# A change to a kernel

A Trainium2 kernel in raw Bass. Each change is traced through the code before it is run; then its result is given, and at the end why.

## The inputs

From the reference program:

~~~python
D_MODEL = 1024
BATCH = 1
SEQ = 256
DEPTH = 2
HEAD_DIM = 64
HG_HEADS = 4
HG_WIDTH = HG_HEADS * HEAD_DIM
HG_CHUNK = 64
ATT_HEADS = 8
ATT_KV_HEADS = 2
ATT_WIDTH = ATT_HEADS * HEAD_DIM
ATT_KV_WIDTH = ATT_KV_HEADS * HEAD_DIM
WINDOW = 128
ROPE_THETA = 10000.0
SG_GROUPS = 4
SG_WIDTH = SG_GROUPS * HEAD_DIM
SG_CHUNK = 128
MIX_WIDTH = HG_WIDTH + ATT_WIDTH + SG_WIDTH
IN_SPLITS = (HG_WIDTH, HG_WIDTH, HG_WIDTH, HG_WIDTH,
             ATT_WIDTH, ATT_KV_WIDTH, ATT_KV_WIDTH,
             SG_WIDTH, SG_WIDTH)
IN_WIDTH = sum(IN_SPLITS)
D_FF = 2816
PLE_DIM = 256
N_NORMS = 8
EPS = 1e-6
MASK_VALUE = -1e30
LB_FLOOR = 1e-30
N_META = 16
N_A_LAYERS = DEPTH // 2
N_B_LAYERS = DEPTH - N_A_LAYERS
CONV_W = 3
N_HEADS = 8
QK_NOPE_DIM = 128
QK_ROPE_DIM = 64
V_DIM = 128
Q_RANK = 384
KV_RANK = 256
Q_BLOCK = 128
N_GROUPS = 8
EXPERTS_PER_GROUP = 8
N_EXPERTS = N_GROUPS * EXPERTS_PER_GROUP
TOP_K_IN_GROUP = 2
D_EXPERT = 256
EXPERT_BLOCK = 128
NORM_EPS = 1e-6
def setup_inputs(seed=0):
    out = dict(first_inputs(seed))
    for name, value in second_inputs(seed + 1).items():
        if name != "x":
            out[name + "_2"] = value
    return out
def setup_inputs(seed=0):
    import zlib
    import numpy as np
    out = dict(_drawn_inputs(seed))
    spreads = {}
    factors = {'attn_sinks': 4.041,
     'norm_mix_g_2': 3.59,
     'norm_ffn_g_2': 3.805,
     'kv_norm_g_2': 8.0,
     'ckv_norm_g_2': 8.0,
     'cq_norm_g_2': 8.0,
     'final_norm_g_2': 2.827}
    for name, (base, spread) in spreads.items():
        noise = np.random.default_rng([zlib.crc32(name.encode()), seed]).standard_normal(out[name].shape)
        drawn = base * np.exp(spread * noise) if base else spread * noise
        out[name] = __import__('jax').numpy.asarray(drawn.astype(out[name].dtype))
    for name, factor in factors.items():
        out[name] = (out[name] * factor).astype(out[name].dtype)
    return out
~~~

## The kernel

This version passes the check below. Parts that the changes do not touch are left out, as marked.

~~~python
from contextlib import ExitStack
import numpy as np
import concourse.bass as bass
from concourse import mybir
F32 = mybir.dt.float32
I32 = mybir.dt.int32
ALU = mybir.AluOpType
ACT = mybir.ActivationFunctionType
AX = mybir.AxisListType
P = 128
D = 1024
KD = D // P
SEQ = 256
DEPTH = 2
META = 16
# ... lines 16 to 24 left out
LN_FLOOR = float(np.log(np.float32(1e-30)))
NG = 8
NE = 64
BLK = 32
TOPK = 2
GROUP = SLOTS
MAX_BLOCKS = NE + (T2 * TOPK) // BLK
MAX_GROUPS = -(-MAX_BLOCKS // GROUP)
# ... lines 33 to 39 left out
C2 = float(np.float32(TWO_PI - C1))
C3 = float(np.float32(TWO_PI - C1 - np.float64(np.float32(C2))))
ROUND = 1.5 * 2.0 ** 23
LEVELS = [64, 32, 16, 8, 4, 2, 1, 0]
def const_table():
# ... lines 45 to 53 left out
    put("ident", (p == c))
    put("ones", np.ones((P, P)))
# ... lines 56 to 60 left out
    first, parts, first_n, n = parts, [], n, 0
# ... lines 62 to 64 left out
    put("iota", np.broadcast_to(c, (P, P)))
    put("block_starts", np.broadcast_to(BLK * (1 + np.arange(8))[None], (P, 8)))
    put("valid", np.concatenate([np.ones((P, 2)), (p < META)], 1))
    put("fold", (p % 32 == c[:, :META]))
    second, parts, second_n, n = parts, first, n, first_n
# ... lines 70 to 72 left out
    first, parts, first_n, n = parts, second, n, second_n
    pos = [np.arange(P) + META, np.arange(P) + META + P, np.minimum(np.arange(P), META - 1)]
    ang = np.stack([q.astype(np.float32)[:, None] * inv2[None] for q in pos], 1).astype(np.float32)
    put("cos2", np.cos(ang.astype(np.float64)).reshape(P, -1))
    put("sin2", np.sin(ang.astype(np.float64)).reshape(P, -1))
    second, parts, n = parts, first, first_n
# ... lines 79 to 85 left out
    put("levels", np.concatenate(masks, 1))
    put("minus_half", np.full((P, 8), -0.5))
    return np.concatenate(parts, 1), np.concatenate(second, 1), at
CONSTS, CONSTS2, CONST_AT = const_table()
NCONST = CONSTS.shape[1]
NCONST2 = CONSTS2.shape[1]
SECOND = ("causal0", "causal1", "causal2", "iota", "block_starts", "valid", "fold", "cos2", "sin2")
ROWS2 = ["norm_mix_g_2", "norm_ffn_g_2", "kv_norm_g_2", "ckv_norm_g_2", "cq_norm_g_2", "conv_w_2",
         "hgrn_lb_logits"]
def expert_parts(gate, up, down):
    layers, experts = gate.shape[:2]
    gu = np.stack([w.reshape(layers, experts, P, 2, 4, 256) for w in (gate, up)], 5)
    gu = gu.transpose(0, 1, 3, 2, 4, 5, 6).reshape(layers, experts, 2, P, PART)
    dn = down.reshape(layers, experts, 2, P, D).transpose(0, 1, 3, 2, 4).reshape(layers, experts, 1, P, PART)
    return np.ascontiguousarray(np.concatenate([gu, dn], 2))
def w_out_rows(w):
    heads = w[:, 256:768].reshape(DEPTH, 2, 4, HD, D).transpose(0, 2, 1, 3, 4).reshape(DEPTH, 512, D)
    return np.ascontiguousarray(np.concatenate([w[:, 0:256], heads, w[:, 768:1024]], 1))
def row_starts(shapes):
    at, n = {}, 0
    for name in ROWS2:
        at[name] = n
# ... lines 108 to 113 stand in the diff
        self.small_loaded = sem("small_loaded")
        self.h_loaded = sem("h_loaded")
        self.gl_ready = sem("gl_ready")
        self.h_half = sem("h_half")
        self.h_turned = sem("h_turned")
        self.xT_act = sem("xT_act")
        self.xT_vec = sem("xT_vec")
        self.h_sq = sem("h_sq")
        self.diag_ready = sem("diag_ready")
        self.r_done = sem("r_done")
        self.y_done = sem("y_done")
        self.y_sq = sem("y_sq")
        self.gate_scaled = sem("gate_scaled")
        self.rows_loaded = sem("rows_loaded")
        self.pad = sem("pad")
        self.h_upd = sem("h_upd")
# ... lines 130 to 202 left out
class MoeSemaphores:
    def __init__(self, sem):
        self.router_loaded = sem("router_loaded")
        self.pe_step = sem("pe_step")
        self.vec_step = sem("vec_step")
        self.act_step = sem("act_step")
        self.routed = sem("routed")
        self.onehot_ready = sem("onehot_ready")
# ... lines 211 to 215 left out
        self.hidden = sem("hidden")
# ... lines 217 to 221 left out
        self.added = sem("added")
def build(nc, A, out):
    ctx = ExitStack()
    with ctx:
        def sb(name, shape, dt=F32):
            return ctx.enter_context(nc.sbuf_tensor(name, shape, dt))
        S = Semaphores(lambda name: ctx.enter_context(nc.semaphore(name)))
# ... lines 229 to 235 left out
        const = sb("const", [P, NCONST])
# ... lines 237 to 240 left out
        arena = sb("arena", [P, ARENA])
        PS = ctx.enter_context(nc.psum_tensor("PS", [P, 8, 512], F32))
# ... lines 243 to 245 left out
        def cst(name):
            o, n = CONST_AT[name]
            return const2[:, o:o + n] if name in SECOND else const[:, o:o + n]
        ident = cst("ident")
# ... lines 250 to 260 left out
        posi = small[:, 106:108].bitcast(I32)
# ... lines 262 to 277 left out
        def take(at, shape):
            n = int(np.prod(shape))
            assert at + n <= ARENA, (at, shape)
            v = arena[:, at:at + n]
            if len(shape) == 2:
                v = v.rearrange("p (a b) -> p a b", a=shape[0])
            elif len(shape) == 3:
                v = v.rearrange("p (a b c) -> p a b c", a=shape[0], b=shape[1])
            elif len(shape) == 4:
                v = v.rearrange("p (a b c d) -> p a b c d", a=shape[0], b=shape[1], c=shape[2])
            return v
# ... lines 289 to 307 left out
        rprod = arena[:, 11264:12288]
# ... lines 309 to 332 left out
        def cols(name, n, first=0):
            return gT2[:, G2[name] + first:G2[name] + first + n]
        def several(name, n):
            return [[ctx.enter_context(nc.semaphore(f"moe{i}_{name}{j}")) for j in range(n)] for i in range(DEPTH)]
        slot_free = several("slot_free", SLOTS)
        gu_loaded, gu_used = several("gu_loaded", 2), several("gu_used", 2)
        HALF = KD // 2
        M = [MoeSemaphores(lambda name: ctx.enter_context(nc.semaphore(f"moe{i}_{name}"))) for i in range(DEPTH)]
        cb = take(0, [2, 2, T2])
        zp = take(1088, [2, T2 + 2])
        cy = take(1636, [2, T2])
        convT = take(2180, [KD, T2])
        rb3, rb3sq = arena[:, 4400:4400 + T2], arena[:, 4672:4672 + T2]
        diag3 = take(4944, [3, P])
        strips = take(5400, [2, 512])
        wr = take(11400, [KD, NG + NE])
        gk = arena[:, 11976:11984]
        lg2 = take(576, [3, NG + NE])
# ... lines 351 to 367 stand in the diff
        hid2 = arena[:, 5680:5936]
        hidT = take(5936, [2, P])
        ysb = arena[:, 6704:7728]
        weightsT = arena[:, 7728:7728 + T2]
        weights_, weights1 = take(8000, [3, P]), take(8400, [3, P])
        wgt = {i: arena[:, 10800 + 4 * i:10803 + 4 * i] for i in range(2)}
        lat = take(0, [3, KV_RANK + ROPE2 + Q_RANK])
        ckvT = take(2112, [2, T2])
        cqT = take(2656, [3, T2])
        krT = arena[:, 3472:3472 + T2]
        qrT = take(3744, [NH2 // 2, T2])
        val = take(4832, [3, NH2 * P])
        qr = take(7904, [3, NH2 * ROPE2])
        qro = take(9440, [3, NH2 * ROPE2])
        kro = take(10976, [3, 2, ROPE2])
        knT, qnT = xT2, xT
# ... lines 384 to 388 left out
        def mla_weights(sp, groups):
# ... lines 390 to 392 left out
            for half in range(2):
                sp.wait_ge(gu_used[0][half], groups * GROUP)
# ... lines 395 to 415 left out
        def mla_pe(pe, turn):
# ... lines 417 to 430 left out
            for t in range(3):
                w = META if t == 2 else P
                for bank, c0 in ((3, 0), (4, P), (5, 320), (6, 320 + P), (7, 320 + 2 * P)):
                    nc.tensor.transpose(PS[:, bank, xcol(t)], lat[0:w, t, c0:c0 + P], ident[0:w, 0:w])
                last = nc.tensor.transpose(PS[:, 0, xcol(t)], kro[0:w, t].rearrange("p a b -> p (a b)"), ident[0:w, 0:w])
# ... lines 436 to 469 left out
            for pair in range(NH2 // 2):
                b = bank_of(n)
                for t in range(3):
                    w = META if t == 2 else P
                    last = nc.tensor.transpose(PS[:, b, xcol(t)], qro[0:w, t, pair * P:(pair + 1) * P], ident[0:w, 0:w])
# ... lines 475 to 492 left out
            def outputs(s):
# ... lines 494 to 496 left out
                for i in range(4):
                    for c in pieces:
                        ck = META if c == 2 else P
                        last = nc.tensor.transpose(PS[0:ck, b + i, c * P:c * P + w], prob[s % 2][0:w, i, xcol(c)], ident[0:w, 0:w])
# ... lines 501 to 518 left out
        def mla_act(act):
# ... lines 520 to 567 left out
            act.dma_start(rows[:, 3, :], A["final_norm_g_2"].unsqueeze(0).to_broadcast([P, D])).then_inc(S.final_loaded, 16)
        def mla_vec(dve, rstd, turned):
            v_, settle = nc.vector, dve.drain
            kv_gain = cols("kv_norm_g_2", 8)
            for u, (t, n) in enumerate(((0, 0), (0, 1), (1, 0), (1, 1))):
                dve.wait_ge(S.h2_turned, H2_TURNED[2] + u + 1)
                v_.tensor_tensor(xT2[:, 4 * n:4 * n + 4, xcol(t)], PS[:, 4 + u, :].rearrange("p (k w) -> p k w", w=P),
                                 kv_gain[:, 4 * n:4 * n + 4].unsqueeze(2).to_broadcast([P, 4, P]), ALU.mult).then_inc(S.h2T_vec, 1)
# ... lines 576 to 584 left out
            def rotate(w, ts, x, heads, out, scratch):
                nt = ts.stop - ts.start
                cs, sn = [cst(n).rearrange("p (t d) -> p t d", d=32)[0:w, ts].unsqueeze(2).to_broadcast([w, nt, heads, 32])
# ... lines 588 to 594 left out
                for e, (a, b, op) in enumerate([(pr[0], pr[1], ALU.subtract), (pr[2], pr[3], ALU.add)]):
                    o = out(e)
                    if o.shape[2] != heads:
                        a, b = a.to_broadcast([w, nt, o.shape[2], 32]), b.to_broadcast([w, nt, o.shape[2], 32])
# ... lines 599 to 626 left out
            def masked(s):
# ... lines 628 to 631 left out
                v_.scalar_tensor_tensor(pv, PS[0:w, b:b + 4, 0:nk], (P + ROPE2) ** -0.5,
                                        cst(f"causal{t}")[0:w, 0:nk].unsqueeze(1).to_broadcast([w, 4, nk]), ALU.mult, ALU.add)
                settle()
                v_.tensor_reduce(smax[0:w, b:b + 4], pv, AX.X, ALU.max)
# ... lines 636 to 638 left out
            for s, (t, hf) in enumerate(STEPS):
# ... lines 640 to 645 left out
                v_.tensor_tensor(xn[0:w, t, hf * 512:(hf + 1) * 512].rearrange("p (h e) -> p h e", e=P),
                                 PS[0:w, b, :].rearrange("p (h e) -> p h e", e=P),
                                 srden[0:w, b:b + 4].unsqueeze(2).to_broadcast([w, 4, P]), ALU.mult).then_inc(S.mla_out, 1)
# ... lines 649 to 662 left out
        def experts(sp, i):
# ... lines 664 to 666 left out
            def gate_up(e, j, half):
                part(e, j, half).then_inc(gu_loaded[i][half], 16)
            def down(e, j):
                part(e, j, 2).then_inc(M[i].dn_loaded, 16)
            for half in range(2):
                for j in range(GROUP):
                    if half == 0:
                        sp.wait_ge(slot_free[i][j], 1)
                    gate_up(slice(j, j + 1), j, half)
            for j in range(GROUP):
                down(slice(j, j + 1), j)
            sp.wait_ge(M[i].routed, 1)
            groups = sp.value_load(ng[0:1, 0:1], min_val=NE // GROUP, max_val=MAX_GROUPS)
            with sp.Fori(1, groups) as g:
                es = [sp.value_load(eid[0:1, bass.ds(g * GROUP + j, 1)], min_val=0, max_val=NE - 1) for j in range(GROUP)]
                for half in range(2):
                    sp.wait_ge(gu_used[i][half], g * GROUP)
                    for j in range(GROUP):
                        gate_up(bass.ds(es[j], 1), j, half)
# ... lines 686 to 705 left out
        def h2_square(b, half_at, t, n):
            act = nc.scalar
            if half_at is not None:
# ... lines 709 to 711 left out
        def meta_copied(dve, b, turned_at, bank, outs):
            dve.wait_ge(S.h2_turned, H2_TURNED[b] + turned_at)
            for dst, gain in outs:
                last = nc.vector.tensor_tensor(dst[:, :, 0:META], PS[:, bank, 0:KD * META].rearrange("p (k w) -> p k w", w=META),
                                               gain.unsqueeze(2).to_broadcast([P, KD, META]), ALU.mult)
            last.then_inc(S.h2T_vec, 1)
        def last_quarter(dve, b, turned_at, gain):
            dve.wait_ge(S.h2_turned, H2_TURNED[b] + turned_at)
            nc.vector.tensor_tensor(xT[:, 4:8, xcol(1)], PS[:, 3, :].rearrange("p (k w) -> p k w", w=P),
                                    gain[:, 4:8].unsqueeze(2).to_broadcast([P, 4, P]), ALU.mult).then_inc(S.h2T_vec, 1)
# ... lines 722 to 725 left out
        def h2_turn(b, t, n, bank, half_at):
# ... lines 727 to 729 left out
            if t == 2:
                for k in range(KD):
                    last = pe.transpose(PS[:, bank, k * META:(k + 1) * META], h[0:META, 2, k * P:(k + 1) * P], ident[0:META, 0:META])
            else:
                for k in range(4):
                    last = pe.transpose(PS[:, bank, k * P:(k + 1) * P], h[:, t, (4 * n + k) * P:(4 * n + k + 1) * P], ident)
            last.then_inc(S.h2_turned, 1)
        def out_projection(pe, i, src, slots):
# ... lines 738 to 744 left out
            def logits(t, ks=range(KD)):
                r = META if t == 2 else P
                for k in ks:
                    last = mm(PS[0:r, 4, t * (NG + NE):(t + 1) * (NG + NE)], lhsT=xT[:, k, xcol(t)], rhs=wr[:, k, :],
# ... lines 749 to 767 left out
            for n in range(2):
                last = mm(PS[0:META, 6 + n, :], lhsT=cst("fold"), rhs=strips[:, n, :], start=True, stop=True)
# ... lines 770 to 786 left out
            logits(1, range(4, KD)).then_inc(M[i].pe_step, 1)
# ... lines 788 to 836 left out
        def moe_act(act, i, r):
# ... lines 838 to 846 left out
            act.wait_ge(M[i].vec_step, 1)
            a_.activation(r8[2], r8[1], ACT.Exp).then_inc(M[i].act_step, 1)
            act.wait_ge(M[i].vec_step, 2)
            a_.activation(r1[4], r1[3], ACT.Exp).then_inc(M[i].act_step, 1)
            act.wait_ge(M[i].routed, 1)
            groups = act.value_load(ng[0:1, 0:1], min_val=NE // GROUP, max_val=MAX_GROUPS)
            act.sem_inc(M[i].y_copied, 1)
            with act.Fori(0, groups) as g:
                act.wait_ge(gu_used[i][1], g * GROUP + GROUP)
                act.wait_ge(M[i].hidden, g + 1)
# ... lines 857 to 862 left out
        def second_vec(dve, rstd, turned):
# ... lines 864 to 869 left out
            for t in range(3):
                w = META if t == 2 else P
                last = v_.tensor_scalar(diag3[0:w, t, 0:w], ident[0:w, 0:w], rs[0:w, t:t + 1], None, ALU.mult)
# ... lines 873 to 893 left out
            moe_vec(dve, 0, 29)
            mla_vec(dve, rstd, turned)
            moe_vec(dve, 1, 33)
            for t in range(2):
                dve.wait_ge(S.h2_sq, 5 + t)
                v_.tensor_scalar(ms[:, t:t + 1], ssq[:, 0, t:t + 1], EPS, None, ALU.add).then_inc(S.ms_ready, 1)
            dve.wait_ge(S.final_loaded, 16)
            for t in range(2):
                dve.wait_ge(S.rstd_ready, 35 + t)
                v_.scalar_tensor_tensor(xn[:, t, :], h[:, t, :], rs[:, t:t + 1], rows[:, 3, :], ALU.mult, ALU.mult).then_inc(S.out_ready, 1)
        def moe_vec(dve, i, r):
            v_, settle = nc.vector, dve.drain
            dve.wait_ge(S.const2_loaded, 16)
            dve.wait_ge(M[i].router_loaded, 48)
            out_vec(dve, i, cols("norm_ffn_g_2", 8, 8 * i))
            v_.memset(lg2, 0.0)
# ... lines 910 to 915 stand in the diff
            def first_of(dst, vals, top, cand, least):
                v_.tensor_tensor(cand, vals, b8(top), ALU.is_equal)
                settle()
                v_.scalar_tensor_tensor(cand, cand, -1000.0, iota8, ALU.mult, ALU.add)
                settle()
# ... lines 921 to 926 stand in the diff
                v_.tensor_scalar(lg2[0:w, t, :], PS[0:w, 4, t * (NG + NE):(t + 1) * (NG + NE)], rs[0:w, t:t + 1], None, ALU.mult)
            settle()
            gl8 = lg2[:, :, 0:NG]
            v_.tensor_reduce(r1[0], gl8, AX.X, ALU.max)
            settle()
            v_.tensor_tensor(r8[1], gl8, b8(r1[0]), ALU.subtract).then_inc(M[i].vec_step, 1)
            first_of(r8[3], gl8, r1[0], r8[0], r1[1])
            settle()
            tmp = e1.rearrange("p t (e g) -> p t e g", e=8)
            v_.tensor_tensor(tmp, lg2[:, :, NG:].rearrange("p t (g e) -> p t e g", g=NG),
                             r8[3].unsqueeze(2).to_broadcast([P, 3, 8, 8]), ALU.mult)
            settle()
            v_.tensor_reduce(r8[4], tmp, AX.X, ALU.add)
            settle()
            v_.tensor_reduce(r1[1], r8[4], AX.X, ALU.max)
            settle()
            first_of(r8[5], r8[4], r1[1], r8[0], r1[2])
            settle()
            v_.scalar_tensor_tensor(r8[6], r8[5], -1e30, r8[4], ALU.mult, ALU.add)
            settle()
            v_.tensor_reduce(r1[2], r8[6], AX.X, ALU.max)
            settle()
            v_.tensor_tensor(r1[3], r1[2], r1[1], ALU.subtract).then_inc(M[i].vec_step, 1)
            first_of(r8[7], r8[6], r1[2], r8[0], r1[5])
            v_.tensor_tensor(r8[8], r8[3], b8(cst("valid")), ALU.mult)
            settle()
            for dst, one in ((e1, r8[5]), (e2, r8[7])):
                v_.tensor_tensor(dst.rearrange("p t (g e) -> p t g e", g=NG), r8[8].unsqueeze(3).to_broadcast([P, 3, 8, 8]),
                                 one.unsqueeze(2).to_broadcast([P, 3, 8, 8]), ALU.mult)
            settle()
            v_.tensor_tensor(msel, e1, e2, ALU.add)
            settle()
# ... lines 959 to 964 stand in the diff
            settle()
            v_.tensor_tensor(r1[6], r1[6], r1[7], ALU.mult)
            settle()
# ... lines 968 to 974 stand in the diff
            settle()
# ... lines 976 to 1021 stand in the diff
                    v_.tensor_scalar(weights1[:, t, :], iota, pos[:, 3 + t:4 + t], wgt[1][:, t:t + 1], ALU.is_equal, ALU.mult)
                settle()
                v_.tensor_tensor(weights_, weights_, weights1, ALU.add).then_inc(M[i].weights_ready, 1)
            def add_outputs(g):
                for t in range(3):
# ... lines 1027 to 1049 stand in the diff
                weights()
                settle()
                selection()
                dve.wait_ge(M[i].silu, g + 1)
                v_.tensor_tensor(hid2, sl, PS[:, 2, DE:2 * DE], ALU.mult).then_inc(M[i].hidden, 1)
                add_outputs(g)
                gathered(g + 1)
            for t, banks in ((0, 6), (1, 0), (2, 2))[0:3 - i]:
                dve.wait_ge(M[i].combined, 3 * groups + t + 1)
                if i == 0 and t < 2:
                    for n in range(2):
                        c = slice(512 * n, 512 * n + 512)
                        v_.tensor_tensor(h[:, t, c], h[:, t, c], PS[:, banks + n, :], ALU.add).then_inc(S.h2_half, 1)
                else:
                    w = META if t == 2 else P
                    v_.tensor_tensor(tile2(h[0:w, t, :]), tile2(h[0:w, t, :]), PS[0:w, banks:banks + 2, :],
                                     ALU.add).then_inc(S.h2_half, 1)
        def second_pe(pe, turn, loaded, dense):
# ... lines 1068 to 1074 left out
            for x in range(KD):
# ... lines 1076 to 1081 left out
                for s in range(3):
# ... lines 1083 to 1085 left out
                    if x == 0 and s == 1:
                        pe.wait_ge(S.diag_ready, 3 * DEPTH + 1)
                        for t in range(3):
                            r = META if t == 2 else P
                            spread_ = mm(PS[:, 7, xcol(t)], lhsT=cst("ones")[0:r, :], rhs=diag3[0:r, t, 0:r], start=True, stop=True)
                        spread_.then_inc(S.r_done, 1)
                last.then_inc(S.conv_products, 1)
                if j == 1:
                    pe.drain().then_inc(unit_free[slot] if slot < 2 else slot_free[0][slot], 1)
            for j in range(2):
                loaded(17, j)
            pe.wait_ge(S.conv_ready, KD - 1)
            out_projection(pe, 0, convT, (0, 1))
            moe_pe(pe, 0)
            mla_pe(pe, turn)
            out_projection(pe, 1, xT, (3, 0))
            moe_pe(pe, 1)
        def dense_rows(src, w, bank, t, width, kk, at=0):
            rows_ = META if t == 2 else P
            for k in range(kk):
                last = nc.tensor.matmul(PS[0:rows_, bank, at:at + width], lhsT=src[:, k, xcol(t)], rhs=w[:, k, 0:width],
                                        start=k == 0, stop=k == kk - 1)
# ... lines 1108 to 1121 stand in the diff
                for k in range(HALF * half, HALF * half + HALF):
                    for t in range(3):
                        w = META if t == 2 else P
                        last = mm(PS[:, half, (k % HALF) * P:(k % HALF + 1) * P], lhsT=xn[0:w, t, k * P:(k + 1) * P],
# ... lines 1126 to 1133 stand in the diff
                w = META if t == 2 else P
                if t == 0:
                    pe.wait_ge(M[i].y_copied, n + 1)
                if bank == 6:
                    pe.wait_ge(M[i].added, 3 * n + t + 1)
                for c in range(2):
                    last = mm(PS[0:w, bank + c, :], lhsT=weightsT[:, P * t:P * t + w], rhs=ysb[:, c * 512:(c + 1) * 512],
                              start=True, stop=True)
                last.then_inc(M[i].combined, 1)
            gu = [ring[:, j, 0:2 * PART].rearrange("p (k w) -> p k w", k=KD) for j in range(GROUP)]
            with pe.Fori(0, groups) as g:
                for half in range(2):
                    pe.wait_ge(M[i].xgT_ready, 2 * g + half + 1)
                    pe.wait_ge(gu_loaded[i][half], g * 64 + 64)
                    for k in range(HALF * half, HALF * half + HALF):
                        for j in range(GROUP):
                            last = mm(PS[BLK * j:BLK * (j + 1), 2, :], lhsT=xgT[:, k, j * BLK:(j + 1) * BLK],
                                      rhs=gu[j][:, k, :], start=k == 0, stop=k == KD - 1)
                            if k % HALF == HALF - 1:
                                last.then_inc(gu_used[i][half], 1)
                combine(g, 0)
                select(g + 2, 0)
                combine(g, 1)
                select(g + 2, 1)
                combine(g, 2)
                pe.wait_ge(M[i].hidden, g + 2)
                for f in range(2):
                    last = nc.tensor.transpose(PS[:, 3, f * P:(f + 1) * P], hid2[:, f * P:(f + 1) * P], ident)
                pe.wait_ge(M[i].weights_ready, g + 1)
                for t in range(3):
                    w = META if t == 2 else P
                    last = nc.tensor.transpose(PS[:, 4, P * t:P * t + w], weights_[0:w, t, :], ident[0:w, 0:w])
# ... lines 1166 to 1168 left out
                for n in range(2):
                    for f in range(2):
                        for j in range(GROUP):
                            w = ring[:, j, 4096:6144].rearrange("p (f n) -> p f n", f=2)
                            last = mm(PS[BLK * j:BLK * (j + 1), 4 + n, :], lhsT=hidT[:, f, j * BLK:(j + 1) * BLK],
# ... lines 1174 to 1180 left out
        def _(sp):
# ... lines 1182 to 1191 left out
            sp.dma_start(const[:, :], A["const_table"]).then_inc(S.const_loaded, 16)
# ... lines 1193 to 1245 left out
        def _(pool):
            nc_ = nc.gpsimd
            def rstd(r, n):
                pool.wait_ge(S.ms_ready, r + 1)
                nc_.tensor_tensor(rs[:, 0:n], ms[:, 0:n], cst("minus_half")[:, 0:n], ALU.pow).then_inc(S.rstd_ready, 1)
            pool.wait_ge(S.const_loaded, 16)
            def power(n, dst, src, count):
                pool.wait_ge(S.ms_ready, n + 1)
                nc_.tensor_tensor(dst, src, cst("minus_half")[:, 0:count], ALU.pow).then_inc(S.rstd_ready, 1)
            with pool.Fori(0, DEPTH) as l:
                pool.wait_ge(S.h_upd, 4 * l + 1)
                pool.sem_inc(S.pad, 1)
                n0 = POWS * l
                power(n0, rsh, msh, 2)
                for i in range(4):
                    nc_.dma_start(rows[:, i, :], A["norm_gains"][bass.ds(l, 1), 2 * i + 1, :].to_broadcast([P, D])).then_inc(S.rows_loaded, 16)
# ... lines 1262 to 1264 left out
                nc_.dma_start(lng[:, :], A["sg_ln_gain"][bass.ds(l, 1), :].to_broadcast([P, 256])).then_inc(S.rows_loaded, 16)
                nc_.dma_start(hgn[:, :], A["hgrn_norm_gain"][bass.ds(l, 1), :].to_broadcast([P, HD])).then_inc(S.rows_loaded, 16)
                nc_.dma_start(sinks[:, :], A["attn_sinks"][bass.ds(l, 1), :].to_broadcast([P, 8])).then_inc(S.rows_loaded, 16)
# ... lines 1268 to 1281 left out
        def _(act):
# ... lines 1283 to 1300 left out
            def ffn(m):
                def one(f, b, first=False):
                    act.wait_ge(S.gate_scaled, FT * m + f + 1)
                    if not first:
# ... lines 1305 to 1440 left out
        def _(dve):
            v_ = nc.vector
            settle = dve.drain
            def rstd(r, n, width, sums=None, sq=None):
                dve.wait_ge(S.square_done, (r - POWS * DEPTH + 2 * DEPTH if sq is None else sq) + 1)
                if sums is not None:
                    v_.tensor_reduce(ss[:, 0:n], sums, AX.X, ALU.add)
# ... lines 1448 to 1458 left out
            def post(l, i, n0, factor, src, made=None):
# ... lines 1460 to 1462 left out
                def half(v, u):
                    return v[:, u // 2, 512 * (u % 2):512 * (u % 2) + 512]
                def gained(u):
                    if made is None:
# ... lines 1467 to 1470 left out
                    v_.scalar_tensor_tensor(half(xn, u), src(u), factor, rows[:, i, 512 * (u % 2):512 * (u % 2) + 512],
# ... lines 1472 to 1476 left out
                def updated(t):
                    settle()
                    dve.wait_ge(S.rstd_ready, POWS * l + n0 + t + 1)
                    for u in (2 * t, 2 * t + 1):
                        v_.scalar_tensor_tensor(half(h, u), half(xn, u), rsy[:, t:t + 1], half(h, u),
# ... lines 1482 to 1487 left out
                if made is None:
# ... lines 1489 to 1495 left out
            def h_copied(q, g0):
                dve.wait_ge(S.h_turned, 4 * q + 4)
                v_.tensor_tensor(xT[:, 4:8, xcol(1)], PS[:, 3, :].rearrange("p (k w) -> p k w", w=P),
                                 gl[:, g0 + 4:g0 + 8].unsqueeze(2).to_broadcast([P, 4, P]), ALU.mult).then_inc(S.xT_vec, 1)
# ... lines 1500 to 1503 left out
            def spread(n, bank):
                for t in range(2):
                    last = v_.tensor_scalar(diag[:, t, :], ident, rsh[:, t:t + 1], None, ALU.mult)
# ... lines 1507 to 1510 left out
            def ffn(m):
                def one(f, b, first=False):
# ... lines 1513 to 1517 left out
                    if not first:
# ... lines 1519 to 1525 left out
            def mixer(l):
                rb2 = rb[:, :].unsqueeze(1).to_broadcast([P, 2, 2 * P])
# ... lines 1528 to 1534 left out
                v_.scalar_tensor_tensor(w1, fs, 0.0, w3, ALU.min, ALU.subtract)
                settle()
                v_.tensor_tensor(w2, w1, fs, ALU.subtract)
# ... lines 1538 to 1549 left out
                for c in range(2):
                    v_.tensor_tensor_scan(w1[:, c, :], cst("ones")[:, 0:1].to_broadcast([P, 256]), w5[:, c, :], 0.0,
# ... lines 1552 to 1554 left out
                def distance(i):
# ... lines 1556 to 1558 left out
                    v_.tensor_tensor(dif[:, i % 2].rearrange("p c (n s) -> p (c n) s", s=2 * s), b,
                                     b[:, :, s - 1:s].to_broadcast([P, n, 2 * s]), ALU.subtract).then_inc(S.hgrn_vec, 1)
# ... lines 1561 to 1568 left out
                def gathered(i):
                    settle()
                    dve.wait_ge(S.hgrn_pe, 10 * l + 1 + i)
                    b = 2 * (i % 2)
                    if i == 0:
                        v_.tensor_copy(att10, PS[:, b:b + 2, 0:256].rearrange("p a (c n) -> p a c n", c=2))
                    else:
                        dve.sem_inc(S.pad, 1)
                        m = cst("levels")[:, (i - 1) * P:i * P].bitcast(I32)
                        v_.copy_predicated(att.rearrange("p a b c q -> p (a b c) q"), m.unsqueeze(1).to_broadcast([P, 8, P]),
                                           PS[:, b:b + 2, :].rearrange("p a (c q) -> p (a c) q", q=P))
                def rotated(n, ts, c0, heads, place):
# ... lines 1581 to 1583 left out
                    cs, sn = [tab[:, ts, :].unsqueeze(2).to_broadcast([P, nt, heads, 32]) for tab in (rope_cos, rope_sin)]
# ... lines 1585 to 1589 left out
                    for e, (a, b, op) in enumerate([(pr[0], pr[1], ALU.subtract), (pr[2], pr[3], ALU.add)]):
# ... lines 1591 to 1602 left out
                def scored(i):
# ... lines 1604 to 1607 left out
                    bias = cst("window")[:, P:2 * P] if i == 0 else cst("window")
                    v_.scalar_tensor_tensor(probs[i], PS[:, 5:7, :].rearrange("p a (h k) -> p (a h) k", k=w), HD ** -0.5,
                                            bias.unsqueeze(1).to_broadcast([P, n, w]), ALU.mult, ALU.add)
                    settle()
                    v_.tensor_reduce(top[:, hs], probs[i], AX.X, ALU.max)
# ... lines 1613 to 1616 left out
                    v_.tensor_tensor(sink[:, hs], sinks[:, hs], top[:, hs], ALU.subtract).then_inc(S.scores_ready, 1)
                def scaled(i):
# ... lines 1619 to 1626 left out
                    v_.tensor_tensor(probs[i], probs[i], inv[:, hs].unsqueeze(2).to_broadcast([P, n, w]),
# ... lines 1628 to 1630 left out
                for i in range(8):
# ... lines 1632 to 1640 left out
                    if i:
                        gathered(i - 1)
                dve.drain().then_inc(S.hgrn_vec, 1)
                scored(0)
                gathered(7)
                dve.drain().then_inc(S.hgrn_vec, 1)
                gathered(8)
# ... lines 1648 to 1654 left out
                v_.tensor_tensor(sgwT, PS[:, 3, :].rearrange("p (g t) -> p g t", g=4),
                                 cst("upto").unsqueeze(1).to_broadcast([P, 4, P]), ALU.mult)
                dve.drain().then_inc(S.sgw_ready, 1)
                dve.wait_ge(S.z_copied, 8 * l + 8)
                v_.tensor_reduce(mean, z[:, :, 1536:1792], AX.X, ALU.add)
# ... lines 1660 to 1666 left out
                v_.tensor_reduce(ss[:, 0:8], wsq.rearrange("p c (h e) -> p (c h) e", e=HD), AX.X, ALU.add)
# ... lines 1668 to 1671 left out
                v_.tensor_tensor(wv, PS[:, 2, :].rearrange("p (n e) -> p n e", e=HD),
                                 rs[:, 0:8].unsqueeze(2).to_broadcast([P, 8, HD]), ALU.mult)
                settle()
                v_.tensor_tensor(wv, wv, hgn[:, :].unsqueeze(1).to_broadcast([P, 8, HD]), ALU.mult)
# ... lines 1676 to 1686 left out
                v_.tensor_tensor(sgm_mix.rearrange("p t (g e) -> p t g e", e=HD),
                                 PS[:, 7, :].rearrange("p (t g e) -> p t g e", t=2, e=HD),
                                 sgb[:, :].unsqueeze(1).unsqueeze(3).to_broadcast([P, 2, 4, HD]), ALU.add)
# ... lines 1690 to 1693 left out
            def ple(l):
                dve.wait_ge(S.proj_done, l + 1)
                def half(u):
                    return sgm[:, u // 2, 512 * (u % 2):512 * (u % 2) + 512]
                def made(u):
                    dve.wait_ge(S.gate_ready, 4 * l + u + 1)
                    v_.tensor_tensor(half(u), half(u), PS[:, 4 + u, :], ALU.mult).then_inc(S.ple_ready, 1)
                post(l, 3, 12, 1.0, half, made)
# ... lines 1702 to 1708 left out
            v_.tensor_tensor(lbt[:, 0:2], lg[:, 0:2], lbt[:, 12:14], ALU.subtract)
            v_.tensor_tensor(lbt[:, 2:4], lg[:, 2:4], lbt[:, 12:14], ALU.subtract).then_inc(S.lb_vec, 1)
# ... lines 1711 to 1716 left out
            v_.tensor_tensor(lb[:, 1, 0, :], lbt[:, 2:4], lbt[:, 10:12], ALU.subtract)
            v_.tensor_tensor(lb[:, 1, 1, :], lbt[:, 0:2], lbt[:, 10:12], ALU.subtract)
# ... lines 1719 to 1721 left out
            v_.tensor_tensor(lb[:, 1, 2, :], lb[:, 1, 1, :], lb[:, 1, 0, :], ALU.subtract)
            v_.tensor_copy(posf, posi)
            settle()
            ang = arena[:, 0:64].rearrange("p (t d) -> p t d", t=2)
            k1 = arena[:, 64:128].rearrange("p (t d) -> p t d", t=2)
            k2 = arena[:, 128:192].rearrange("p (t d) -> p t d", t=2)
            for t in range(2):
                v_.tensor_scalar(ang[:, t, :], cst("inv_freq"), posf[:, t:t + 1], None, ALU.mult)
# ... lines 1730 to 1737 left out
            for k, dst, quarter in ((k1, rope_sin, 0.0), (k2, rope_cos, np.pi / 2)):
# ... lines 1739 to 1744 left out
                v_.tensor_scalar(dst[:, :, :], dst[:, :, :], float(quarter), 3.1415925, ALU.add, ALU.min)
# ... lines 1746 to 1751 left out
            dve.sem_inc(S.h_half, 4)
# ... lines 1753 to 1778 left out
        def _(pe):
            mm = nc.tensor.matmul
            def turn():
                for t in range(3):
                    pe.wait_ge(S.xn_ready, 2 * DEPTH + t + 1)
                    w = META if t == 2 else P
                    for k in range(KD):
                        o = (PS[:, 2 * t + k // 4, (k % 4) * P:(k % 4) * P + P] if t < 2
                             else PS[:, 4, k * w:(k + 1) * w])
                        last = nc.tensor.transpose(o, xn[0:w, t, k * P:(k + 1) * P], ident[0:w, 0:w])
                    last.then_inc(S.xn_turned, 1)
                pe.wait_ge(S.xT_ready, 2 * DEPTH + 1)
            def h_turn(q):
                for t in range(2):
                    for n in range(2):
                        pe.wait_ge(S.h_half, 4 * q + 2 * t + n + 1)
                        for k in range(4):
                            last = nc.tensor.transpose(PS[:, 2 * t + n, k * P:(k + 1) * P],
                                                       h[:, t, (4 * n + k) * P:(4 * n + k + 1) * P], ident)
# ... lines 1798 to 1801 left out
            def spread(n, bank):
                pe.wait_ge(S.diag_ready, n + 1)
                for t in range(2):
                    last = mm(PS[:, bank, t * P:(t + 1) * P], lhsT=cst("ones"), rhs=diag[:, t, :], start=True, stop=True)
# ... lines 1806 to 1808 left out
            def ffn(l, m, u0, n, with_p=False):
# ... lines 1810 to 1823 left out
                def down_part(local, t, n, first=False, final=False):
                    slot, j = (u0 + local // 2) % SLOTS, local % 2
                    w = ring[:, slot, 4096:6144].rearrange("p (j n) -> p j n", j=2)
                    return mm(PS[:, 2 * t + n, :], lhsT=hid[:, j, t * P:(t + 1) * P],
                              rhs=w[:, j, n * 512:(n + 1) * 512], start=first, stop=final,
                              skip_group_check=True)
                def down(f, local, first=False):
                    pe.wait_ge(S.hidden_ready, FT * m + 8 * f[0] + local + 1)
                    for t in range(2):
                        for n in range(2):
                            last = down_part(local, t, n, first)
# ... lines 1835 to 1838 left out
                down([0], 0, first=True)
# ... lines 1840 to 1865 left out
            def mixer(l):
# ... lines 1867 to 1917 left out
                def k_turn():
                    pe.wait_ge(S.roped, 3 * l + 1)
                    for t in range(2):
                        last = nc.tensor.transpose(PS[:, 7, t * P:(t + 1) * P], rot[:, t, 512:640], ident)
                    last.then_inc(S.qk_turned, 1)
                def q_turn(t):
                    pe.wait_ge(S.roped, 3 * l + 2 + t)
                    for j in range(4):
                        last = nc.tensor.transpose(PS[:, 5 + t, j * P:(j + 1) * P], rot[:, t, j * P:(j + 1) * P], ident)
# ... lines 1927 to 1941 left out
                def probs_turn(i):
# ... lines 1943 to 1945 left out
                    for n in range(8):
                        last = nc.tensor.transpose(PS[:, b + n // 4, (n % 4) * P:(n % 4 + 1) * P], p[:, n * P:(n + 1) * P], ident)
# ... lines 1948 to 1958 left out
                def rows_turn(n):
                    pe.wait_ge(S.xn_ready, 2 * l + n + 1)
                    for k in range(2):
                        for t in range(2):
                            c0 = 768 * n + k * P
                            last = nc.tensor.transpose(PS[:, 5 + n, k * 256 + t * P:k * 256 + (t + 1) * P],
                                                       xn[:, t, c0:c0 + P], ident)
# ... lines 1966 to 1996 left out
                for g in range(4):
                    last = nc.tensor.transpose(PS[:, 3, g * P:(g + 1) * P], sgw[:, g, :], ident)
# ... lines 1999 to 2046 left out
            def p_turn(l):
# ... lines 2048 to 2050 left out
                for t in range(2):
                    for k in range(2):
                        last = nc.tensor.transpose(PS[:, 7, k * 256 + t * P:k * 256 + (t + 1) * P], pv[:, t, k * P:(k + 1) * P], ident)
# ... lines 2054 to 2074 left out
            for f in unit_free:
                pe.sem_inc(f, 1)
            pe.wait_ge(S.const_loaded, 16)
            pe.wait_ge(S.small_loaded, 16 * (2 + len(ROWS2)))
            nc.tensor.transpose(PS[:, 0, 0:P], gT1[:, :], ident)
            nc.tensor.transpose(PS[:, 1, 0:n_rows2], gT2[0:n_rows2, :], ident[0:n_rows2, 0:n_rows2]).then_inc(S.rowsT_done, 1)
# ... lines 2081 to 2111 left out
~~~

## The check

Each version is built for the chip and then run in the instruction-level simulator with its race detector on. The run must end, and the outputs must be finite and agree with the reference within bounds. A version can fail by a data race, a semaphore race, a deadlock, NaN or inf, wrong values, a read of memory that it has not written, or a refusal by the build. The simulator fills memory that was never written with NaN and refuses most reads of bytes that still belong to an earlier tile. The race detector takes semaphore waits and drains, with what follows from them, as order. Queue order serves between TensorE's matmuls and transposes, except in the row-tile case below; on another engine it does not order a compute instruction's write after an earlier compute instruction's read, whatever the distance. It also counts as data races, when nothing orders them, two engines on one PSUM bank and 32-partition quadrant, reads included; two matmuls from different row tiles of one tiling mode into one bank and quadrant; and two Pool instructions in which different Q7 cores both read or both write the same 16 partitions, the cores being counted from each operand's start partition. A wait on an engine's compute instruction covers its earlier compute instructions. Most reads of SBUF or PSUM bytes last written under another tensor's name are refused, padding included.

## Change 1, to the kernel above

~~~diff
--- before.py
+++ after.py
@@ -108,6 +108,7 @@
         n += int(np.prod(shapes[name])) // P
     return at, n
 ARENA = 12288
+WARM = CONST_AT["levels"][0]
 class Semaphores:
     def __init__(self, sem):
         self.const_loaded = sem("const_loaded")
@@ -351,17 +352,20 @@
         r8 = [take(800 + 24 * i, [3, 8]) for i in range(10)]
         r1 = [arena[:, 1044 + 4 * i:1047 + 4 * i] for i in range(12)]
         e1, e2, msel, rsel, ta, tb = [take(1100 + 192 * i, [3, NE]) for i in range(6)]
+        e12 = take(1100, [2, 3, NE])
+        tab = take(1868, [2, 3, NE])
+        rank6, slot6, over6, extra6 = [arena[:, 3280 + 6 * i:3286 + 6 * i].rearrange("p (a t) -> p a t", a=2) for i in range(4)]
         sums = take(1100 + 192 * 2, [5, NE])
         thr = take(2252, [NE, 8])
         nextra, xend, xstart, first_slot, extra_slot = [arena[:, 2764 + 64 * i:2828 + 64 * i] for i in range(5)]
-        dg = arena[:, 3084:3148]
+        dg = arena[:, 8800:8864]
         endcol = arena[:, 3148:3149]
         cmpe = arena[:, 3152:3184]
         eid = arena[:, 3184:3280].bitcast(I32)
-        ng = arena[:, 3280:3281].bitcast(I32)
-        pos = arena[:, 3292:3298]
-        cmpk = arena[:, 3300:3308]
-        ngf = arena[:, 3308:3309]
+        ng = arena[:, 3150:3151].bitcast(I32)
+        pos = arena[:, 3304:3310]
+        cmpk = arena[:, 3140:3148]
+        ngf = arena[:, 3149:3150]
         oh1, onehot = take(3312, [3, P]), take(3696, [3, P])
         xgT = take(4400, [KD, P])
         sl = arena[:, 5424:5680]
@@ -910,6 +914,7 @@
             settle()
             h2_rstd(dve, 2 * i + 1, r)
             iota = cst("iota")
+            v_.tensor_scalar(first_slot, iota[:, 0:NE], float(BLK), None, ALU.mult)
             iota8 = iota[:, 0:8].unsqueeze(1).to_broadcast([P, 3, 8])
             def b8(v):
                 return v.unsqueeze(2).to_broadcast([P, 3, 8])
@@ -921,6 +926,14 @@
                 v_.tensor_reduce(least, cand, AX.X, ALU.min)
                 settle()
                 v_.tensor_tensor(dst, cand, b8(least), ALU.is_equal)
+            def first_selection():
+                for t in range(3):
+                    v_.tensor_scalar(oh1[:, t, :], iota, pos[:, t:t + 1], None, ALU.is_equal)
+                settle()
+                for t in range(3):
+                    last = v_.scalar_tensor_tensor(onehot[:, t, :], iota, pos[:, 3 + t:4 + t], oh1[:, t, :],
+                                                   ALU.is_equal, ALU.add)
+                last.then_inc(M[i].onehot_ready, 1)
             dve.wait_ge(M[i].pe_step, 1)
             for t in range(3):
                 w = META if t == 2 else P
@@ -959,6 +972,9 @@
             v_.tensor_tensor(sums[:, 3, :], msel[:, 0, :], msel[:, 1, :], ALU.add)
             settle()
             v_.tensor_tensor(sums[:, 4, :], sums[:, 3, :], msel[:, 2, :], ALU.add).then_inc(M[i].vec_step, 1)
+            v_.tensor_tensor(tab, e12, first_slot.unsqueeze(1).unsqueeze(1).to_broadcast([P, 2, 3, NE]), ALU.mult)
+            settle()
+            v_.tensor_reduce(slot6, tab, AX.X, ALU.add)
             dve.wait_ge(M[i].act_step, 2)
             v_.tensor_reduce(r1[6], r8[2], AX.X, ALU.add)
             v_.tensor_scalar(r1[7], r1[4], 1.0, None, ALU.add)
@@ -968,7 +984,18 @@
             v_.reciprocal(wgt[0], r1[6])
             settle()
             v_.tensor_tensor(wgt[1], wgt[0], r1[4], ALU.mult)
+            rank = PS[:, 6, 0:192].rearrange("p (t e) -> p t e", t=3).unsqueeze(1).to_broadcast([P, 2, 3, NE])
             dve.wait_ge(M[i].pe_step, 2)
+            v_.tensor_tensor(tab, e12, rank, ALU.mult)
+            settle()
+            v_.tensor_reduce(rank6, tab, AX.X, ALU.add)
+            settle()
+            v_.tensor_scalar(over6, rank6, float(BLK), float(BLK * MAX_BLOCKS), ALU.is_ge, ALU.mult)
+            v_.tensor_tensor(pos.rearrange("p (a t) -> p a t", a=2), rank6, slot6, ALU.add)
+            settle()
+            v_.tensor_tensor(pos.rearrange("p (a t) -> p a t", a=2), pos.rearrange("p (a t) -> p a t", a=2), over6, ALU.add)
+            settle()
+            first_selection()
             cnt = PS[:, 6, 192:256]
             v_.tensor_tensor(thr, cnt.unsqueeze(2).to_broadcast([P, NE, 8]),
                              cst("block_starts").unsqueeze(1).to_broadcast([P, NE, 8]), ALU.is_gt)
@@ -976,46 +1003,23 @@
             v_.tensor_reduce(nextra, thr, AX.X, ALU.add)
             settle()
             v_.tensor_tensor_scan(xend, cst("ones")[:, 0:NE], nextra, 0.0, ALU.mult, ALU.add)
-            v_.tensor_scalar(first_slot, iota[:, 0:NE], float(BLK), None, ALU.mult)
-            settle()
-            v_.tensor_tensor(xstart, xend, nextra, ALU.subtract)
+            settle()
             v_.tensor_tensor(dg, xend, ident[:, 0:NE], ALU.mult)
             v_.tensor_scalar(cmpk, iota[:, 0:8], float(GROUP), xend[:, NE - 1:NE], ALU.mult, ALU.is_lt)
-            v_.tensor_scalar(ta, PS[:, 6, 0:192].rearrange("p (t e) -> p t e", t=3), float(BLK), None, ALU.is_ge)
-            settle()
-            v_.scalar_tensor_tensor(extra_slot, xstart, float(BLK), first_slot, ALU.mult, ALU.subtract)
+            settle()
             v_.tensor_reduce(endcol, dg, AX.X, ALU.add)
             v_.tensor_reduce(ngf, cmpk, AX.X, ALU.add)
             settle()
-            v_.tensor_scalar(extra_slot, extra_slot, float(BLK * (NE - 1)), None, ALU.add)
+            v_.tensor_scalar(cmpe[0:NE, :], iota[0:NE, 0:32], endcol[0:NE, :], None, ALU.is_ge).then_inc(M[i].vec_step, 1)
             v_.tensor_scalar(ngf, ngf, float(NE // GROUP), None, ALU.add)
-            v_.tensor_tensor(rsel, PS[:, 6, 0:192].rearrange("p (t e) -> p t e", t=3),
-                             first_slot.unsqueeze(1).to_broadcast([P, 3, NE]), ALU.add)
-            settle()
-            v_.tensor_scalar(cmpe[0:NE, :], iota[0:NE, 0:32], endcol[0:NE, :], None, ALU.is_ge).then_inc(M[i].vec_step, 1)
+            v_.tensor_copy(eid[:, 0:NE], iota[:, 0:NE])
+            settle()
             v_.tensor_copy(ng, ngf)
-            v_.tensor_copy(eid[:, 0:NE], iota[:, 0:NE])
-            v_.tensor_tensor(ta, ta, extra_slot.unsqueeze(1).to_broadcast([P, 3, NE]), ALU.mult)
-            settle()
-            v_.tensor_tensor(rsel, rsel, ta, ALU.add)
-            settle()
-            v_.tensor_tensor(ta, e1, rsel, ALU.mult)
-            v_.tensor_tensor(tb, e2, rsel, ALU.mult)
-            settle()
-            v_.tensor_reduce(pos[:, 0:3], ta, AX.X, ALU.add)
-            v_.tensor_reduce(pos[:, 3:6], tb, AX.X, ALU.add)
-            settle()
-            def selection(first=False):
-                if not first:
-                    v_.tensor_scalar(pos, pos, -float(P), None, ALU.add)
-                settle()
-                for t in range(3):
-                    v_.tensor_scalar(oh1[:, t, :], iota, pos[:, t:t + 1], None, ALU.is_equal)
-                settle()
-                for t in range(3):
-                    last = v_.scalar_tensor_tensor(onehot[:, t, :], iota, pos[:, 3 + t:4 + t], oh1[:, t, :],
-                                                   ALU.is_equal, ALU.add)
-                last.then_inc(M[i].onehot_ready, 1)
+            v_.tensor_tensor(xstart, xend, nextra, ALU.subtract)
+            def selection():
+                v_.tensor_scalar(pos, pos, -float(P), None, ALU.add)
+                settle()
+                first_selection()
             def weights():
                 for t in range(3):
                     v_.tensor_scalar(weights_[:, t, :], iota, pos[:, t:t + 1], wgt[0][:, t:t + 1], ALU.is_equal, ALU.mult)
@@ -1027,23 +1031,37 @@
                     w = META if t == 2 else P
                     dve.wait_ge(M[i].combined, 3 * g + t + 1)
                     v_.tensor_tensor(tile2(h[0:w, t, :]), tile2(h[0:w, t, :]), PS[0:w, 6:8, :], ALU.add).then_inc(M[i].added, 1)
-            def gathered(n):
-                for half in range(2):
+            def gathered(n, only=None):
+                for half in range(2) if only is None else (only,):
                     ks = slice(HALF * half, HALF * half + HALF)
                     dve.wait_ge(M[i].selected, 2 * n + half + 1)
                     v_.tensor_tensor(xgT[:, ks], PS[:, half, :].rearrange("p (k w) -> p k w", w=P),
                                      gk[:, ks].unsqueeze(2).to_broadcast([P, HALF, P]), ALU.mult).then_inc(M[i].xgT_ready, 1)
-            selection(first=True)
+            gathered(0, 0)
+            dve.wait_ge(M[i].pe_step, 3)
+            v_.tensor_scalar(eid[:, NE:NE + 32], PS[:, 7, 0:32], float(NE - 1), None, ALU.min).then_inc(M[i].routed, 1)
+            gathered(0, 1)
             v_.memset(ysb, 0.0)
             v_.memset(weightsT, 0.0)
             settle()
-            dve.wait_ge(M[i].pe_step, 3)
-            v_.tensor_scalar(eid[:, NE:NE + 32], PS[:, 7, 0:32], float(NE - 1), None, ALU.min).then_inc(M[i].routed, 1)
+            dve.sem_inc(M[i].hidden, 1)
+            dve.sem_inc(M[i].added, 1)
+            v_.scalar_tensor_tensor(extra_slot, xstart, float(BLK), first_slot, ALU.mult, ALU.subtract)
+            settle()
+            v_.tensor_scalar(extra_slot, extra_slot, float(BLK * (NE - 1)), None, ALU.add)
+            settle()
+            v_.tensor_tensor(tab, e12, extra_slot.unsqueeze(1).unsqueeze(1).to_broadcast([P, 2, 3, NE]), ALU.mult)
+            v_.tensor_scalar(over6, rank6, float(BLK), None, ALU.is_ge)
+            settle()
+            v_.tensor_reduce(extra6, tab, AX.X, ALU.add)
+            v_.tensor_tensor(pos.rearrange("p (a t) -> p a t", a=2), rank6, slot6, ALU.add)
+            settle()
+            v_.tensor_tensor(extra6, extra6, over6, ALU.mult)
+            settle()
+            v_.tensor_tensor(pos.rearrange("p (a t) -> p a t", a=2), pos.rearrange("p (a t) -> p a t", a=2), extra6, ALU.add)
+            settle()
             dve.wait_ge(M[i].routed, 1)
             groups = dve.value_load(ng[0:1, 0:1], min_val=NE // GROUP, max_val=MAX_GROUPS)
-            dve.sem_inc(M[i].hidden, 1)
-            dve.sem_inc(M[i].added, 1)
-            gathered(0)
             dve.wait_ge(S.xn2_ready, i + 1)
             with dve.Fori(0, groups) as g:
                 dve.wait_ge(M[i].y_copied, g + 1)
@@ -1108,14 +1126,17 @@
             return last
         def moe_pe(pe, i):
             mm = nc.tensor.matmul
+            def warm(n):
+                for _ in range(n):
+                    mm(PS[:, 5, :], lhsT=ident, rhs=const[:, WARM:WARM + 512], start=True, stop=True)
+            warm(9)
             pe.wait_ge(M[i].vec_step, 3)
             mm(PS[:, 6, 192:256], lhsT=cst("ones"), rhs=sums[:, 4, :], start=True, stop=True)
             mm(PS[:, 6, 0:64], lhsT=cst("before"), rhs=msel[:, 0, :], start=True, stop=True)
             mm(PS[:, 6, 64:192], lhsT=cst("before"), rhs=sums[:, 1:3, :], start=True, stop=False)
             last = mm(PS[:, 6, 64:192], lhsT=cst("ones"), rhs=sums[:, 0:4:3, :], start=False, stop=True)
             last.then_inc(M[i].pe_step, 1)
-            pe.wait_ge(M[i].vec_step, 4)
-            mm(PS[:, 7, 0:32], lhsT=cst("ones")[0:NE, :], rhs=cmpe[0:NE, :], start=True, stop=True).then_inc(M[i].pe_step, 1)
+            warm(4)
             def select(n, half):
                 if half == 0:
                     pe.wait_ge(M[i].onehot_ready, n)
@@ -1126,8 +1147,10 @@
                                   rhs=onehot[0:w, t, :], start=t == 0, stop=t == 2)
                 last.then_inc(M[i].selected, 1)
             pe.wait_ge(S.xn2_ready, i + 1)
-            for half in range(2):
-                select(1, half)
+            select(1, 0)
+            pe.wait_ge(M[i].vec_step, 4)
+            mm(PS[:, 7, 0:32], lhsT=cst("ones")[0:NE, :], rhs=cmpe[0:NE, :], start=True, stop=True).then_inc(M[i].pe_step, 1)
+            select(1, 1)
             pe.wait_ge(M[i].routed, 1)
             groups = pe.value_load(ng[0:1, 0:1], min_val=NE // GROUP, max_val=MAX_GROUPS)
             def combine(n, t, bank=6):
~~~

### Trace

1. Hunks in order.
   - `WARM` is the column of "levels" in `const`.
   - The arena map gains `e12` 1100..1484, `tab` 1868..2252, and `rank6/slot6/over6/extra6` 3280..3304. `dg` moves to 8800..8864, `ng` to 3150, `pos` to 3304..3310, `cmpk` to 3140..3148, `ngf` to 3149.
   - `first_slot` is made early, and `first_selection` is split out.
   - `slot6` is made after `vec_step` 3. `rank6`, `over6`, `pos` and the first one-hot come straight after `pe_step` 2.
   - The count chain is reordered and the rest of `pos` deferred.
   - `gathered(0)` is split round the `eid` write, and the `hidden`/`added` increments now come before the `routed` wait.
   - PE gains `warm(9)` and `warm(4)` in bank 5, and the bank 7 product moves between the two halves of `select(1, ·)`.

2. Arena overlaps. `e1` is 1100..1292 and `e2` 1292..1484, so `e12` is exactly both. `ta`+`tb` is 1868..2252, which equals `tab`. `sums` is 1484..1804 and is not touched by `tab`. `cmpk` ends at 3148, then come `endcol` 3148, `ngf` 3149, `ng` 3150, `cmpe` 3152..3184, `eid` 3184..3280, the four sixes 3280..3304, `pos` to 3310 and `oh1` from 3312. All are disjoint. `dg` lies after `weights1` (8400..8784) and before `wgt` (10800). In layer 1 it covers old `qr` bytes (7904..9440), whose users precede the output projection. Other names at 8800 may stand in omitted lines; the printed ones do not collide.

3. Does early `first_slot` (2956..3020) overwrite live data? For i=0 it lies in `convT` (2180..4356), which PE reads in `out_projection`. For i=1 it lies in `cqT` (2656..3472). The write stands after `out_vec` and `h2_rstd`. The rstd of h needs the projection sums of all three tiles, since `rs[0:w, t:t+1]` is used for t=0..2. Those sums come after PE's reads of the sources. `iota` is behind `const2_loaded`. The first reader of `first_slot` comes many `settle()` later. Closed as far as the printed lines reach.

4. Operand shapes. `tensor_tensor(tab, e12, ...)` is [P,2,3,64], three free dims, as the [P,3,8,8] products are. `rank` views bank 6 as [P,3,64], unsqueezed and broadcast over a. It is the only PSUM tensor input, and the Trainium skill (PSUM) says a second one would read as zeros. The reduce over X gives [P,2,3], matching `rank6` and `slot6`. `pos` as (a t) puts e1 in 0:3 and e2 in 3:6, as before. Legal.

5. DVE hazards through the first selection. `tensor_reduce(slot6, tab)` reads `tab`; the next write of `tab` is after `pe_step` 2, with the `settle()` calls of the weight chain between. `tab` write, settle, `rank6`, settle, `over6` and `pos`, settle, `pos += over6`, settle, selection: each read-after-write has a drain. The Trainium skill (VectorE) wants a wait there, and the check takes drains as order. PE meanwhile reads `sums`/`msel`, which nothing writes.

6. First-group values. With rank 5 in expert 2, pos = 69, right for group 0. With rank 32 in expert 0, `over6` = 32·MAX_BLOCKS, at least 2048, so pos is outside 0..127 and gets no one-hot. The old pos was at least 2048 for it as well. An invalid meta row has e1=e2=0 and pos=0 as before; `select` uses only rows 0:w. Equal.

7. Final pos. `extra_slot` = 32·xstart − 32e + 2016. For rank ≥ 32, pos = rank + 32e + `extra_slot` = rank + 32·xstart + 2016. Rank 32 with xstart 0 gives 2048, the first slot of block 64. `over6` is recomputed as 0/1 after its earlier reader settled, and `tab` and `pos` likewise. `xstart` is written before `gathered(0, 0)` and read after the settle following the memsets. The last add has a settle before the loop. `weights()` at g=0 uses this pos, and `selection()` subtracts 128 before group 1. Correct.

8. Counts and `ng`. `xend` by scan, settle, `dg` and `cmpk`, settle, `endcol` and `ngf`, settle, `cmpe` and the in-place `ngf`, settle, `ng`. Is `ng` safe for `value_load`? `routed` is incremented by the later `eid[:, NE:NE + 32]` write, and a wait on it covers earlier DVE instructions. DVE work in `moe_vec` after `routed` writes, among others, `tab`, `extra_slot`, `over6`, `extra6` and `pos`; none of its writes touches 3150 or 3184..3280. The old `ng` at 3280 would have met `rank6`, but it has moved. Closed.

9. Circular waits. PE: `vec_step` 3, products, `pe_step` 2, `warm(4)`, `xn2_ready`, `onehot_ready` 1, `select(1,0)` → `selected` 1, `vec_step` 4, bank 7 → `pe_step` 3, `select(1,1)` → `selected` 2, `routed`. DVE: `onehot_ready` 1, `vec_step` 4, waits `selected` 1, waits `pe_step` 3, `routed`, waits `selected` 2. Every wait refers to something already issued without a return dependence. `xn2_ready` was already needed before `selected`; its producer is in omitted lines, but `vec_step` 4 comes before any DVE wait on PE's select. No cycle is found.

10. Increments of `hidden` and `added`. They follow `memset(ysb)`, `memset(weightsT)` and `settle()`, so zeros are in place. `combine(0, 0)` waits `added` 1 before writing banks 6 and 7; DVE's reads of bank 6 (`rank`, `cnt`) and 7 (`eid`) are before that settle, and later DVE code uses only `rank6`. ACT waits `hidden` 1 for g=0 and PE waits g+2, so the thresholds stay. DVE itself makes all increments in order.

11. Gather halves. `gathered(0,0)` reads bank 0 while PE writes 7, then 1; different banks. `xgT_ready` goes 1, 2 as before. At trip g, PE waits 2g+1 and 2g+2 before `select(g+2, ·)` rewrites banks 0 and 1. DVE rewrites `onehot` in `selection()` of g=0 after having waited `selected` 2; in a middle trip `gathered(g)` gives 2g+2, and the last trip is the same. Closed. `select(1,0)` now starts without `vec_step` 4, but after `onehot_ready`, which is itself after the `pe_step` 2 wait, so DVE's transposed copies from bank 0 are past.

12. Warm matmuls. Output is 512 fp32, one bank, `start=True`; queue order serves between these 128-row matmuls and other TensorE instructions. Reads are `ident` and `const[:, WARM:WARM+512]`. "levels" is not in `SECOND`, and eight uses of 128 columns (`gathered` i=1..8) make it 1024 wide. `const_loaded` is waited. Does another engine still read bank 5? Bank 4 holds logits; 6 and 7 hold meta sums, and 6 later the ranks. A bank 5 transpose, if there is one in the omitted projection lines, would feed `xT`, which the logits before `warm(9)` consume. Mla readers of bank 5 precede the projection input. In the loop bank 5 is next written by PE itself in `PS[..., 4 + n, :]`. Inside layer 0 → 1 the y copies are long past. No printed access conflicts, though the omitted lines hold the definitive bank list.

13. Weighing. No fault is found. The riskiest new accesses are the warm writes into bank 5, closed by the logits' dependence on `xT`, and the deferred recomputation of `pos`, closed by the settle before the loop and the relocation of `ng`. Residual risk lies in omitted users of bank 5 and of column 8800. The forecast is a pass.

Verdict before the run: it passes the check (chance of passing: 85 in 100).

### Result

The version passed the check. It also gave the right result on a Trainium2 chip.

## Why change 1 passed

A near version failed with a data race:

~~~text
RaceCondition: Single-core race (core 0)
READ(arena) without proper synchronization with prior op WRITE(arena) which is DVE instruction #775, but this READ is only synchronized with DVE instructions through #774.
Prior Instruction I-2822 : DVE Memset out=[dt.float32@arena_set+6704:[[12288, 128], [1, 1024]]] mode=Const constant=0 
Current Instruction I-5123 :  PE Matmult wait:S[moe0_added]>=R[PE_tmp_5120] out=[dt.float32@PS_set+3072:[[4096, 128], [1, 512]]] in=[dt.float32@arena_set+6704:[[12288, 128], [1, 512]], dt.float32@arena_set+7728:[[12288, 128], [1, 128]]] start_tensor_calc=True stop_tensor_calc=True tile_size=(128, 128) tile_position=(0, 0) 
~~~

From that version to this one:

~~~diff
--- before.py
+++ after.py
@@ -1038,6 +1038,4 @@
                     v_.tensor_tensor(xgT[:, ks], PS[:, half, :].rearrange("p (k w) -> p k w", w=P),
                                      gk[:, ks].unsqueeze(2).to_broadcast([P, HALF, P]), ALU.mult).then_inc(M[i].xgT_ready, 1)
-            dve.sem_inc(M[i].hidden, 1)
-            dve.sem_inc(M[i].added, 1)
             gathered(0, 0)
             dve.wait_ge(M[i].pe_step, 3)
@@ -1047,4 +1045,6 @@
             v_.memset(weightsT, 0.0)
             settle()
+            dve.sem_inc(M[i].hidden, 1)
+            dve.sem_inc(M[i].added, 1)
             v_.scalar_tensor_tensor(extra_slot, xstart, float(BLK), first_slot, ALU.mult, ALU.subtract)
             settle()
~~~

The easiest place to break is the zero fill of `ysb` and `weightsT`. In the first trip `combine(g, 0)` multiplies both before any group has filled them, so it needs the zeros. For bank 6 and t = 0, n = 0, PE waits `added` ≥ 1, the value `dve.sem_inc(M[i].added, 1)` supplies.

In the passing version that increment follows both memsets and `settle()`, a drain, so the wait orders PE's reads after the writes. Before the change the same order held: the memsets and their `settle()` preceded both increments.

The near version put the increments before `gathered(0, 0)`, ahead of the memsets. Its message names that pair: DVE Memset #775 of 1024 columns at arena+6704, which is `ysb`, against a Matmult waiting on `moe0_added`, writing PS+3072, bank 6, and reading 6704 and 7728 (`weightsT`). PE was ordered only through #774, likely the multiply of `gathered(0, 1)`, whose `xgT_ready` PE waits for.

The deciding rule is the check's, shown by the message: a wait orders only work that its increment follows. The code supplies the positions.

The trace in hindsight. The forecast was right. Step 10 decided it: "They follow `memset(ysb)`, `memset(weightsT)` and `settle()`, so zeros are in place", followed by the `added` 1 threshold of `combine(0, 0)`. Steps 2, 3, 9 and 12 leaned in part on omitted lines: users of column 8800, the readers before early `first_slot`, the producer of `xn2_ready`, and the bank 5 list. The result settles these four for this check: no conflict and no deadlock was reported. Step 13 ranked bank 5 and the deferred `pos` as riskiest, while the near version broke at the place step 10 had closed.

To carry over. When independent work is hoisted past a bare `sem_inc` on one engine, list the writes which that increment publishes, here the zero fills read by the first trip's product, and check that they and a drain still stand before it.
